# A change to a kernel

A Trainium2 kernel in raw Bass. Each change is traced through the code before it is run; then its result is given, and at the end why.

## The inputs

From the reference program:

~~~python
D_MODEL = 1024
BATCH = 1
SEQ = 512
DEPTH = 1
D_A = D_MODEL
K_A = 3
D_B = D_MODEL
K_B = 31
N_MEM = 256
N_HEADS = 4
HEAD_DIM = D_MODEL // N_HEADS
D_ATT = N_HEADS * HEAD_DIM
N_BRANCH = 3
D_FF = 2816
K_F = 3
EPS = 1e-6
IN_SPLITS = (3 * D_A, 3 * D_A + 2 * D_B, 3 * D_A + 2 * D_B + D_ATT)
D_IN = 3 * D_A + 2 * D_B + D_ATT + N_BRANCH * D_MODEL
N_MIXERS = 4
NEG = -1e30
BIG = 1e30
T5_BUCKETS = 32
T5_MAX_DIST = 128
ATTN_HEADS = 16
HEAD_DIM_2 = D_MODEL // ATTN_HEADS
KV_HEADS = 4
GQA = ATTN_HEADS // KV_HEADS
Q_BLOCK = 128
SWA_WINDOW = 128
RWKV_HEAD = 64
RWKV_HEADS = D_MODEL // RWKV_HEAD
RWKV_LORA_W = 64
RWKV_LORA_A = 64
RWKV_GN_EPS = 64e-5
NSA_CMP_LEN = 32
NSA_CMP_STRIDE = 16
NSA_CMP_HIDDEN = 128
NSA_SEL_LEN = 64
NSA_TOPK = 16
NSA_WINDOW = 512
NSA_SEL_QCHUNK = 64
LRU_WIDTH = 1280
LRU_BLOCKS = 16
LRU_BLOCK = LRU_WIDTH // LRU_BLOCKS
LRU_C = 8.0
CONV_WIDTH = 4
_drawn_inputs = setup_inputs
def setup_inputs(seed=0):
    out = dict(first_inputs(seed))
    for name, value in second_inputs(seed + 1).items():
        if name != "x":
            out[name + "_2"] = value
    return out
def setup_inputs(seed=0):
    import zlib
    import numpy as np
    out = dict(_drawn_inputs(seed))
    spreads = {}
    factors = {'norm_mix_g': 2.859,
     'norm_mem_g': 8.0,
     'b_gate': 8.0,
     'conv_b_bias': 4.177,
     'ln_b_g': 7.733,
     'ln_b_b': 8.0,
     'norm_ffn_g': 4.333,
     'norm_final_g': 2.913,
     'norm_g_2': 5.023,
     'a_sinks_2': 33.825}
    for name, (base, spread) in spreads.items():
        noise = np.random.default_rng([zlib.crc32(name.encode()), seed]).standard_normal(out[name].shape)
        drawn = base * np.exp(spread * noise) if base else spread * noise
        out[name] = __import__('jax').numpy.asarray(drawn.astype(out[name].dtype))
    for name, factor in factors.items():
        out[name] = (out[name] * factor).astype(out[name].dtype)
    return out
~~~

## The kernel

This version passes the check below. Parts that the changes do not touch are left out, as marked.

~~~python
from contextlib import ExitStack
import concourse.bass as bass
from concourse import mybir
F32 = mybir.dt.float32
F32R = mybir.dt.float32r
ALU = mybir.AluOpType
ACT = mybir.ActivationFunctionType
AX_X = mybir.AxisListType.X
P = 128
SEQ = 512
D = 1024
KT = D // P
MEM = 256
# ... lines 14 to 17 left out
EPS = 1e-6
NEG = -1e30
UNIT = KT * P
SLOTS = 4
# ... lines 22 to 31 left out
R_QKV = 47
R_Z = 50
# ... lines 34 to 39 stand in the diff
CONV_ENDS = 3
LN_MEAN = 4
LN_CENTRE = {5: (0, 1), 6: (2, 3), 7: (4, 5), 8: (6, 7)}
LN_TOTAL = 9
LN_ROOT = 10
LN_TILES = {11: (0, 1), 12: (2, 3), 13: (4, 5), 14: (6, 7)}
PARAMS = {}
# ... lines 47 to 52 left out
N_PARAMS = _at
N_MEM, N_X, N_LN, N_FFN, N_FINAL, N_LAST = range(6)
def build(nc, weights, x, mem, params, consts, table, onehot, out):
    with ExitStack() as ctx:
        base = 16512
        top = [0]
        def sb(name, shape, dt, kb=None):
            n = 4
            for v in shape[1:]:
                n *= v
            if kb is None:
                at = TEMPS + top[0]
                top[0] += (n + 31) // 32 * 32
            else:
                at = int(kb * 1024)
            return nc.alloc_sbuf_tensor_at(name, shape, dt, offset=base + at)
        TEMPS = 185 * 1024
        def sem(name):
            return ctx.enter_context(nc.semaphore(name))
# ... lines 72 to 74 left out
        h_high = sb("h_high", [P, KT, SEQ], F32R, 48)
        h_low = sb("h_low", [P, KT, SEQ], F32R, 64)
        long_u = sb("long_u", [P, KT, SEQ + 1], F32, 80)
        x_in = sb("x_in", [P, KT, SEQ], F32, 97)
# ... lines 79 to 96 left out
        x2 = sb("x2", [P, KT, SEQ], F32, 48)
        bias = sb("bias", [P, HEADS_B, 2 * P], F32, 64)
        y_res = sb("y_res", [P, KT, SEQ], F32, 80)
# ... lines 100 to 108 left out
        x3 = sb("x3", [P, KT, SEQ], F32, 129)
        result = sb("result", [P, KT, SEQ], F32, 153)
        probs = sb("probs", [P, 4, 2 * P], F32, 177)
        probs_t = sb("probs_t", [P, 2, SEQ], F32, 181)
        sw_probs = [probs, sb("sw_probs1", [P, 4, 2 * P], F32, 169)]
        sw_probs_t = [probs_t, sb("sw_probs_t1", [P, 2, SEQ], F32, 173)]
        par = sb("par", [P, N_PARAMS], F32)
        ones_sb = sb("ones_sb", [P, P], F32)
        ident_sb = sb("ident_sb", [P, P], F32, 96.25)
        gate = sb("gate", [P, 2, SEQ], F32)
        conv_acc = sb("conv_acc", [P, SEQ], F32)
        conv_sum = sb("conv_sum", [P, SEQ], F32)
# ... lines 121 to 129 stand in the diff
        short_t = gate[:, 1, :]
# ... lines 131 to 137 stand in the diff
        onehot_sb = sb("onehot_sb", [32, 3 * P], F32, 68)
        neg_sb = sb("neg_sb", [HEADS_B, 3 * P], F32, 70)
        ones, ident = ones_sb[:, :], ident_sb[:, :]
        def col(name, j):
            return par[:, bass.ds(j + PARAMS[name], 1)]
        acc = ctx.enter_context(nc.psum_tensor("acc", [P, SLOTS, SEQ], F32))
        side = ctx.enter_context(nc.psum_tensor("side", [P, 4, SEQ], F32))
# ... lines 145 to 154 left out
        par_landed = sem("par_landed")
# ... lines 156 to 158 left out
        sum_cleared = sem("sum_cleared")
# ... lines 160 to 165 stand in the diff
        act_low = sem("act_low")
# ... lines 167 to 205 left out
        gained_squared = sem("gained_squared")
# ... lines 207 to 212 stand in the diff
        sw_step = sem("sw_step")
# ... lines 214 to 218 left out
        sw_turned = sem("sw_turned")
# ... lines 220 to 230 left out
        def at_least(eng, s, n):
            if not isinstance(n, int) or n > 0:
                eng.wait_ge(s, n)
# ... lines 234 to 236 left out
        def take_window(act, it):
            p, n = it // 4, it % 4
            act.wait_ge(sw_pv, 2 * it + 2)
            act.activation(o2[:, 4 * p:4 * p + 4, n * P:(n + 1) * P],
                           acc[:, 2 + it % 2, :].rearrange("p (r c) -> p r c", r=4), ACT.Copy).then_inc(sw_out, 1)
        block = ctx.enter_context(nc.Block())
        @block.sync
        def _(sp):
# ... lines 245 to 248 left out
            for i in range(2):
                sp.dma_start(x_in[:, 4 * i:4 * i + 4, :], x[:, 4 * i:4 * i + 4, :]).then_inc(x_landed[i], 16)
# ... lines 251 to 254 left out
            for j in range(KT):
                sp.wait_ge(result_ready, j + 1)
                sp.dma_start(out[:, j, :], result[:, j, :]).then_inc(stored, 16)
# ... lines 258 to 266 stand in the diff
            pool.dma_start(x1[:, :, :], x).then_inc(x_again, 16)
# ... lines 268 to 281 left out
        def _(act):
# ... lines 283 to 290 left out
            def squares(norm, k, src, width, *waits):
                n = KT * norm + k
                for w in waits:
# ... lines 294 to 302 stand in the diff
                    act.activation(high[:, k, :], part[:, k % 2, 0:width], ACT.Copy).then_inc(act_high, 1)
            def gate_of(m, half, bias_col=None):
                act.wait_ge(unit_done, 4 * m + (2 * half + 1))
                at_least(act, taken[2 * half + 1], m)
                act.activation(gate[:, half, :], acc[:, 2 * half, :], ACT.Sigmoid,
                               bias=0.0 if bias_col is None else bias_col).then_inc(taken[2 * half], 1)
# ... lines 309 to 319 stand in the diff
                    ahead(m, s)
                    if m == 0:
                        for k in (2 * s, 2 * s + 1):
                            squares(N_X, k, x_in[:, k, :], SEQ, (x_landed[k // 4], 16))
                    if m < 2:
                        act.wait_ge(unit_done, 4 * m + s + 1)
                        act.activation(k_mem[:, 4 * m + s, :], acc[:, s, 0:MEM], ACT.Copy).then_inc(taken[s], 1)
                    elif s % 2 == 1:
                        act.wait_ge(unit_done, 4 * m + s + 1)
                        at = 4 * P * (m - 2) + 2 * P * (s // 2)
                        for t in range(2):
# ... lines 331 to 339 stand in the diff
                    if s % 2 == 1:
                        gate_of(m, s // 2)
            with act.Fori(R_Q, R_SHORT) as m:
                for s in range(SLOTS):
                    ahead(m, s)
                    act.wait_ge(unit_done, 4 * m + (s + 1))
                    act.activation(q[:, 4 * m + (s - 4 * R_Q), :], acc[:, s, :], ACT.Copy,
                                   scale=1.0 / 16).then_inc(taken[s], 1)
            def attend(head, stage):
                if stage == 1:
                    act.wait_ge(scores_done, head + 1)
                    act.wait_ge(row_max, head + 1)
                    for t in range(4):
                        act.activation(probs[:, t, :], side[:, t // 2, MEM * (t % 2):MEM * (t % 2) + MEM], ACT.Exp,
                                       bias=small[:, 0, t:t + 1], accum_out=small[:, 1, t:t + 1])\
                           .then_inc(exp_done, 1)
                if stage == 3:
                    act.wait_ge(probs_turned, head + 1)
                    at_least(act, pv_done, head)
                    act.activation(probs_t[:, 0, :], side[:, 2, :], ACT.Copy).then_inc(turned_act, 1)
                if stage == 5:
                    act.wait_ge(pv_done, head + 1)
                    for d in range(2):
                        act.activation(o_high[:, 2 * head + d, :], side[:, d, :], ACT.Copy)\
                           .then_inc(o_high_done, 1)
            def short_body(i):
# ... lines 366 to 371 stand in the diff
                        if tile == 0:
                            act.wait_ge(taken[1], R_SHORT)
                        act.activation(short_c, acc[:, s, :], ACT.Copy).then_inc(taken[s], 1)
                    if what == 2:
# ... lines 376 to 382 stand in the diff
                for s in range(SLOTS):
                    ahead(m, s)
                    if s % 2 == 1:
                        gate_of(m, s // 2, col("gate_b", 2 * m + (s // 2 - 2 * first + KT * branch)))
# ... lines 387 to 395 left out
            def ln_work(m, s):
                i = 4 * (m - R_MIX_C) + s
                if i in LN_CENTRE:
# ... lines 399 to 405 stand in the diff
                                   scale=col("ln_g", k)).then_inc(ln_silu, 1)
                    act.wait_ge(ln_silu, k + 1)
                    act.activation(yb_high[:, k, :], part[:, k % 2, :], ACT.Copy).then_inc(ln_high, 1)
# ... lines 409 to 412 left out
            def residual_round(m, first, norm, src):
                for s in range(SLOTS):
# ... lines 415 to 417 left out
                    at_least(act, square_added, n + (KT * norm - 1))
# ... lines 419 to 425 stand in the diff
                    ahead(m, s)
# ... lines 427 to 430 left out
                    at_least(act, ffn_mul, 2 * m + (half - 2 * R_UP - 1))
                    act.activation(ffn_y[s], acc[:, s, :], ACT.Copy, scale=col("ffn_w", w)).then_inc(ffn_first, 1)
                    if s % 2 == 1:
# ... lines 434 to 436 left out
                        act.activation(f_high[:, j, :], part[:, half, :], ACT.Copy).then_inc(ffn_high, 1)
# ... lines 438 to 440 left out
            def down_body(i):
                for e in range(12):
                    m, s, n = 3 * i + (R_DOWN + e // 4), e % 4, 4 * i + e // 3
                    ahead(m, s)
                    if e % 3 == 2:
                        act.wait_ge(taken[e // 3], i + (R_DOWN + 1))
                        at_least(act, square_added, n + (KT * N_FINAL - 1))
                        act.activation(square[:, e // 3 % 2, :], x2[:, n, :], ACT.Square).then_inc(squared, 1)
                        at_least(act, gained_added, n - 1)
                        act.activation(gate[:, e // 3 % 2, :], x2[:, n, :], ACT.Square, scale=col("g_final", n))\
                           .then_inc(gained_squared, 1)
# ... lines 452 to 459 stand in the diff
                    ahead(m, s)
                    act.wait_ge(unit_done, 4 * m + s + 1)
                    act.activation(q2[:, 4 * (m - R_QKV) + s, :], acc[:, s, :], ACT.Copy, scale=1.0 / 8)\
                       .then_inc(taken[s], 1)
            m = R_QKV + 2
            for s in range(SLOTS):
# ... lines 466 to 469 left out
                if s < 2:
                    act.activation(k2[:, s, :], acc[:, s, :], ACT.Copy).then_inc(taken[s], 1)
                else:
                    for t in range(2):
                        act.activation(v2[:, 2 * t:2 * t + 2, :],
                                       acc[:, 2 + t, :].rearrange("p (a c) -> p a c", a=2), ACT.Copy)\
                           .then_inc(taken[2 + t], 1)
            for m in range(R_Z, R_LAST):
                for s in range(SLOTS):
                    ahead(m, s)
                    act.wait_ge(unit_done, 4 * m + s + 1)
# ... lines 481 to 503 stand in the diff
                    act.activation(o2_high[:, k, :], part[:, k % 2, :], ACT.Copy).then_inc(gated_high, 1)
            take_window(act, KT - 1)
            for k in range(4, KT):
                act.wait_ge(gated, k + 1)
# ... lines 508 to 514 stand in the diff
                        used=None, ready=None):
                bank = s if bank is None else bank
                pe.wait_ge(weight_low, 4 * m + (s + 1))
                if first:
                    at_least(pe, taken[bank], uses(m) if used is None else used)
                for b, k in enumerate(blocks):
                    if ready:
                        pe.wait_ge(ready[0], ready[1] + k + 1)
                    for w, v in ((w_high, 0), (w_high, 1), (w_low, 0)):
                        mm = pe.matmul(acc[:, bank, 0:width], w[:, s, b * P:(b + 1) * P], moving[v][:, k, :],
                                       start=first and b == 0 and w is w_high and v == 0,
                                       stop=last and b == len(blocks) - 1 and w is w_low)
                mm.then_inc(unit_done, 1)
            def two(m, s, moving, ready, width=SEQ):
# ... lines 529 to 531 left out
                for k in range(KT):
                    pe.wait_ge(ready[0], ready[1] + k + 1)
                    for i in range(2):
                        for w, v in ((w_high, 0), (w_high, 1), (w_low, 0)):
                            mm = pe.matmul(acc[:, s + i, 0:width], w[:, s + i, k * P:(k + 1) * P],
                                           moving[v][:, k, :], start=k == 0 and w is w_high and v == 0,
                                           stop=k == KT - 1 and w is w_low)
                        if k == KT - 1:
                            mm.then_inc(unit_done, 1)
            def rows(m, s, still, tiles):
# ... lines 542 to 545 left out
                for t in range(tiles):
                    at = 2 * P * (t % half)
                    for k in range(KT):
                        for v, w in ((0, w_high), (0, w_low), (1, w_high)):
                            mm = pe.matmul(acc[:, s + t // half, at:at + 2 * P], still[v][:, k, t * P:(t + 1) * P],
                                           w[:, s:s + 2, k * P:(k + 1) * P], start=k == 0 and v == 0 and w is w_high,
                                           stop=k == KT - 1 and v == 1)
# ... lines 553 to 570 stand in the diff
            pe.wait_ge(act_low, 2 * KT)
# ... lines 572 to 574 left out
            def attend(head, stage):
                if stage == 0:
                    for s in range(SLOTS):
                        pe.wait_ge(taken[s], R_SHORT)
                    at_least(pe, o_low_done, 2 * head)
                    for t in range(4):
                        for d in range(2):
                            mm = pe.matmul(side[:, t // 2, MEM * (t % 2):MEM * (t % 2) + MEM],
                                           q[:, 2 * head + d, t * P:(t + 1) * P], k_mem[:, 2 * head + d, :],
                                           start=d == 0, stop=d == 1)
                    mm.then_inc(scores_done, 1)
                if stage == 2:
                    pe.wait_ge(probs_ready, 4 * head + 4)
                    at_least(pe, turned_act, head)
                    at_least(pe, turned_dve, head)
                    for t in range(4):
                        for b in range(2):
                            mm = pe.transpose(side[:, 2 + b, t * P:(t + 1) * P], probs[:, t, b * P:(b + 1) * P],
                                              ident)
                    mm.then_inc(probs_turned, 1)
                if stage == 4:
                    pe.wait_ge(turned_act, head + 1)
                    pe.wait_ge(turned_dve, head + 1)
                    for d in range(2):
                        for b in range(2):
                            mm = pe.matmul(side[:, d, :], v_mem[:, b, (2 * head + d) * P:(2 * head + d + 1) * P],
                                           probs_t[:, b, :], start=b == 0, stop=b == 1)
                    mm.then_inc(pv_done, 1)
# ... lines 603 to 614 left out
            for m in range(R_MIX_C, R_MIX_B):
                for s in range(SLOTS):
                    product(m, s, h if s % 2 == 0 else (o_high, o_low))
                    i = 4 * (m - R_MIX_C) + s
                    if i == LN_MEAN:
                        pe.wait_ge(conv_step, 32 * KT)
# ... lines 621 to 626 stand in the diff
            product(R_MIX_B, 3, (yb_high, yb_low))
# ... lines 628 to 631 left out
                product(R_OUT, s, (m_high, m_low))
# ... lines 633 to 638 stand in the diff
            with pe.Fori(R_UP + 1, R_DOWN) as m:
# ... lines 640 to 651 left out
            pe.matmul(side[0:HEADS_B, 2, 0:3 * P], table_sb[:, :], onehot_sb[:, :], start=True, stop=True)\
              .then_inc(strip_done, 1)
# ... lines 654 to 662 stand in the diff
                product(R_QKV + 1, s, xn)
# ... lines 664 to 672 left out
            def scores(step):
                g, p, at, n, blocks = window_of(step)
                at_least(pe, sw_step, 6 * (step - 2) + 4)
                for r in range(4):
                    mm = pe.matmul(side[:, 2 * (step % 2) + r // 2, MEM * (r % 2) + P * blocks[0]:MEM * (r % 2) + MEM],
                                   q2[at:at + 64, 4 * p + r, n * P:(n + 1) * P],
                                   k2[at:at + 64, p, (n - 1 + blocks[0]) * P:(n + 1) * P], start=True, stop=True)
                mm.then_inc(sw_scores, 1)
            def turn(step):
                blocks = window_of(step)[4]
                pe.wait_ge(sw_ready, step + 1)
                at_least(pe, sw_turned_act, step)
# ... lines 685 to 691 stand in the diff
                g, p, at, n, blocks = window_of(step)
                pe.wait_ge(sw_turned_act, step + 1)
                at_least(pe, sw_turned_dve, older(step + 1))
                at_least(pe, sw_out, step // 2 - 1)
                for b in blocks:
                    mm = pe.matmul(acc[at:at + 64, 2 + step // 2 % 2, :], v2[:, n - 1 + b, g * 64:(g + 1) * 64],
                                   sw_probs_t[step % 2][:, b, :], start=b == blocks[0], stop=b == 1)
# ... lines 699 to 712 stand in the diff
            for s in range(2, SLOTS):
                product(R_LAST, s, (o2_high, o2_low))
# ... lines 715 to 720 stand in the diff
                if isinstance(m, int) and m >= ROUNDS:
# ... lines 722 to 727 left out
            def clear_sum(n):
                dve.memset(sum_sq[:, :], 0.0).then_inc(sum_cleared, 1)
            def add_square(norm, k, slot, width=SEQ):
                n = k + KT * norm
                dve.wait_ge(squared, n + 1)
                at_least(dve, square_added, n)
                dve.wait_ge(sum_cleared, norm + 1)
# ... lines 735 to 748 stand in the diff
                dve.tensor_tensor(low[:, k, :], part[:, k % 2, 0:width], high[:, k, :].bitcast(F32), ALU.subtract)\
                   .then_inc(act_low, 1)
            def scale_all(norm, first, src, gain, high, low, width):
                dve.wait_ge(rstd_ready, norm + 1)
                for k in range(KT):
                    at_least(dve, act_low, first + k - 1)
# ... lines 755 to 759 left out
            def conv(tile, ops):
                for n in ops:
# ... lines 762 to 768 left out
                    if n == 0:
                        at_least(dve, conv_step, 32 * tile)
                        dve.tensor_scalar(conv_acc[:, :], long_u[:, tile, 0:SEQ], w, col("long_b", tile),
                                          ALU.mult, ALU.add).then_inc(conv_step, 1)
                    elif shift:
                        dve.wait_ge(conv_step, 32 * tile + n)
                        dve.scalar_tensor_tensor(conv_acc[:, shift:SEQ], long_u[:, tile, 1:SEQ + 1 - shift], w,
                                                 conv_acc[:, shift:SEQ], ALU.mult, ALU.add).then_inc(conv_step, 1)
                    else:
                        dve.wait_ge(conv_step, 32 * tile + n)
                        dve.scalar_tensor_tensor(long_u[:, tile, 1:SEQ + 1], long_u[:, tile, 1:SEQ + 1], w,
                                                 conv_acc[:, :], ALU.mult, ALU.add).then_inc(conv_step, 1)
            dve.memset(sum_sq[:, :], 0.0).then_inc(sum_cleared, 1)
            for k in range(KT):
                add_square(N_MEM, k, k % 2, MEM)
            dve.wait_ge(par_landed, 48)
# ... lines 785 to 788 left out
            for m in range(R_KV, R_LONG):
                for s in range(SLOTS):
                    ahead(m, s)
                    if m == 0:
                        add_square(N_X, 2 * s, 0)
# ... lines 794 to 803 stand in the diff
                    if s % 2 == 1:
# ... lines 805 to 807 left out
                        dve.tensor_tensor(long_u[:, 2 * m + (half - 2 * R_LONG), 1:SEQ + 1], acc[:, s, :],
                                          gate[:, half, :], ALU.mult).then_inc(taken[s], 1)
# ... lines 810 to 821 left out
            def attend(head, stage):
                if stage == 1:
                    dve.wait_ge(scores_done, head + 1)
                    dve.tensor_reduce(small[:, 0, :], side[:, 0:2, :].rearrange("p a (b c) -> p (a b) c", b=2),
                                      AX_X, ALU.max, negate=True).then_inc(row_max, 1)
                if stage == 2:
                    dve.wait_ge(exp_done, 4 * head + 4)
                    dve.reciprocal(small[:, 2, :], small[:, 1, :]).then_inc(recip_rows, 1)
                    dve.wait_ge(recip_rows, head + 1)
                    for t in range(4):
                        dve.tensor_scalar(probs[:, t, :], probs[:, t, :], small[:, 2, t:t + 1], None, ALU.mult)\
                           .then_inc(probs_ready, 1)
                if stage == 3:
                    dve.wait_ge(probs_turned, head + 1)
                    at_least(dve, pv_done, head)
                    dve.tensor_copy(probs_t[:, 1, :], side[:, 3, :]).then_inc(turned_dve, 1)
                if stage == 5:
                    dve.wait_ge(pv_done, head + 1)
                    for d in range(2):
                        dve.wait_ge(o_high_done, 2 * head + (d + 1))
                        dve.tensor_tensor(o_low[:, 2 * head + d, :], side[:, d, :],
                                          o_high[:, 2 * head + d, :].bitcast(F32), ALU.subtract)\
                           .then_inc(o_low_done, 1)
            def short_body(i):
                for e in range(12):
# ... lines 847 to 852 stand in the diff
                        dve.wait_ge(unit_done, 4 * m + (s + 1))
                        at_least(dve, short_step, n)
                        dve.tensor_tensor(short_t, acc[:, s, :], short_c, ALU.mult).then_inc(short_step, 1)
                        dve.wait_ge(short_step, n + 1)
                        dve.tensor_scalar(short_y, short_t, col("short_w", 3 * tile + 2), None, ALU.mult)\
# ... lines 858 to 864 left out
                    if what == 2:
                        dve.wait_ge(unit_done, 4 * m + (s + 1))
                        dve.wait_ge(taken[(s - 1) % 4], m + (1 if s else 0))
                        at_least(dve, short_low, tile - 1)
                        dve.tensor_tensor(part[:, t % 2, :], acc[:, s, :], short_y, ALU.mult).then_inc(short_step, 1)
                        dve.wait_ge(short_step, n + 4)
                        dve.memset(small[:, 5, 0:1], 0.0).then_inc(taken[s], 1)
# ... lines 872 to 878 stand in the diff
            def mix_round(m, first, kind, extra=None):
                for s in range(SLOTS):
                    ahead(m, s)
                    if s % 2 == 1:
# ... lines 883 to 889 left out
                        else:
# ... lines 891 to 896 left out
                            dve.memset(small[:, 5, 0:1], 0.0).then_inc(taken[s], 1)
# ... lines 898 to 903 left out
            def ln_work(m, s):
# ... lines 905 to 908 left out
                if i == LN_MEAN:
                    dve.wait_ge(mean_done, 1)
                    dve.tensor_scalar(mean[:, :], side[:, 2, :], 1.0 / D, None, ALU.mult).then_inc(mean_read, 1)
                    dve.wait_ge(mean_read, 1)
                if i in LN_CENTRE:
                    for k in LN_CENTRE[i]:
                        dve.tensor_tensor(long_u[:, k, 1:SEQ + 1], long_u[:, k, 1:SEQ + 1], mean[:, :],
                                          ALU.subtract).then_inc(centred, 1)
                    for k in LN_CENTRE[i]:
# ... lines 918 to 927 stand in the diff
                    dve.tensor_tensor(yb_low[:, k, :], part[:, k % 2, :], yb_high[:, k, :].bitcast(F32),
# ... lines 929 to 940 left out
            def residual_round(m, first, norm, dst, src):
                for s in range(SLOTS):
# ... lines 943 to 945 left out
                    dve.tensor_tensor(dst[:, n, :], acc[:, s, :], src[:, n, :], ALU.add).then_inc(taken[s], 1)
# ... lines 947 to 951 left out
            def up_round(m):
                for s in range(SLOTS):
# ... lines 954 to 959 left out
                    dve.scalar_tensor_tensor(y[:, 1:SEQ], acc[:, s, 0:SEQ - 1], col("ffn_w", w + 1), y[:, 1:SEQ],
                                             ALU.mult, ALU.add).then_inc(ffn_step, 1)
                    dve.wait_ge(ffn_step, 4 * m + (s + 1 - 4 * R_UP))
                    dve.scalar_tensor_tensor(y[:, 2:SEQ], acc[:, s, 0:SEQ - 2], col("ffn_w", w), y[:, 2:SEQ],
                                             ALU.mult, ALU.add).then_inc(taken[s], 1)
                    if s % 2 == 1:
# ... lines 966 to 968 left out
                        dve.tensor_tensor(part[:, half, :], ffn_y[s - 1], y, ALU.mult).then_inc(ffn_mul, 1)
# ... lines 970 to 989 left out
            dve.memset(sum_gained[:, :], 0.0).then_inc(gained_cleared, 1)
            dve.wait_ge(gained_cleared, 1)
            g_final = par[:, PARAMS["g_final"]:PARAMS["g_final"] + KT]
            g_second = par[:, PARAMS["g_second"]:PARAMS["g_second"] + KT]
            dve.tensor_tensor(gain2[:, :], g_final, g_second, ALU.mult).then_inc(gain2_done, 1)
            down_body(0)
            dve.wait_ge(strip_done, 1)
# ... lines 997 to 1035 stand in the diff
                                             bias[:, 4 * g + r, lo:], 1.0, NEG, ALU.add, ALU.max,
                                             sm[:, 3, r:r + 1]).then_inc(sw_step, 1)
                dve.wait_ge(sw_step, 6 * step + 4)
                sink = par[:, PARAMS["sinks"] + 4 * g:PARAMS["sinks"] + 4 * g + 4]
                dve.tensor_tensor(sm[:, 5, :], sm[:, 3, :], sink, ALU.max).then_inc(sw_step, 1)
                dve.wait_ge(sw_step, 6 * step + 5)
                dve.tensor_scalar(sm[:, 0, :], sm[:, 5, :], -1.0, None, ALU.mult).then_inc(sw_minus, 1)
# ... lines 1043 to 1049 stand in the diff
                dve.reciprocal(sm[:, 4, :], sm[:, 4, :]).then_inc(sw_recip, 1)
                dve.wait_ge(sw_recip, step + 1)
                dve.tensor_tensor(pr[:, :, lo:], pr[:, :, lo:],
                                  sm[:, 4, :].unsqueeze(2).broadcast_to((P, 4, 2 * P - lo)), ALU.mult)\
                   .then_inc(sw_ready, 1)
            def gate_tile(k):
                dve.wait_ge(sw_out, 4 * (k // 4) + 4)
                at_least(dve, gated_low, k - 1)
                dve.tensor_tensor(part[:, k % 2, :], o2[:, k, :], z[:, k, :], ALU.mult).then_inc(gated, 1)
            def gated_low_of(k):
                dve.wait_ge(gated_high, k + 1)
                dve.tensor_tensor(o2_low[:, k, :], part[:, k % 2, :], o2_high[:, k, :].bitcast(F32), ALU.subtract)\
                   .then_inc(gated_low, 1)
# ... lines 1063 to 1068 stand in the diff
                if step % 8 >= 2:
                    dve.wait_ge(sw_turned, step + 1)
                    at_least(dve, sw_pv, step - 1)
                    dve.tensor_copy(sw_probs_t[step % 2][:, 0, :], acc[:, 0, :]).then_inc(sw_turned_dve, 1)
                if step + 1 < 2 * KT:
                    normalised(step + 1)
                if step - 1 in GATE_EARLY:
# ... lines 1076 to 1083 stand in the diff
                    gated_low_of(k - 1)
            gated_low_of(KT - 1)
            for m in range(R_LAST, ROUNDS):
                residual_round(m, R_LAST, N_LAST, x3, y_res)
# ... lines 1088 to 1094 stand in the diff
    exact, buckets, far = 16, 32, 128
# ... lines 1096 to 1105 left out
def kernel(**inputs):
# ... lines 1107 to 1141 left out
    params = np.concatenate([
# ... lines 1143 to 1164 left out
~~~

## The check

Each version is built for the chip and then run in the instruction-level simulator with its race detector on. The run must end, and the outputs must be finite and agree with the reference within bounds. A version can fail by a data race, a semaphore race, a deadlock, NaN or inf, wrong values, a read of memory that it has not written, or a refusal by the build. The simulator fills memory that was never written with NaN and refuses most reads of bytes that still belong to an earlier tile. The race detector takes semaphore waits and drains, with what follows from them, as order. Queue order serves between TensorE's matmuls and transposes, except in the row-tile case below; on another engine it does not order a compute instruction's write after an earlier compute instruction's read, whatever the distance. It also counts as data races, when nothing orders them, two engines on one PSUM bank and 32-partition quadrant, reads included; two matmuls from different row tiles of one tiling mode into one bank and quadrant; and two Pool instructions in which different Q7 cores both read or both write the same 16 partitions, the cores being counted from each operand's start partition. A wait on an engine's compute instruction covers its earlier compute instructions. Most reads of SBUF or PSUM bytes last written under another tensor's name are refused, padding included.

## Change 1, to the kernel above

~~~diff
--- before.py
+++ after.py
@@ -34,6 +34,7 @@
 R_LAST = 52
 ROUNDS = 54
 DOWN_SKIPS = 4
+X_TILES = (6, 7, 9, 10, 11, 13, 14, 15)
 CONV_Q = 6
 CONV_SHORT = 108
 CONV_A = 5
@@ -121,9 +122,11 @@
         part = sb("part", [P, 2, SEQ], F32)
         square = sb("square", [P, 2, SEQ], F32)
         sum_sq = sb("sum_sq", [P, SEQ], F32)
-        rstd = sb("rstd", [P, SEQ], F32)
+        stat_col = sb("stat_col", [P, 8], F32)
+        root_col = sb("root_col", [P, 8], F32)
         small = sb("small", [P, 6, 4], F32)
-        sw_small = [small, sb("sw_small1", [P, 6, 4], F32)]
+        sw_small = [small, sb("sw_small1", [P, 6, 4], F32), sb("sw_small2", [P, 6, 4], F32)]
+        sw_probs.append(gate.rearrange("p a (b c) -> p (a b) c", b=2))
         gain2 = sb("gain2", [P, KT], F32)
         assert TEMPS + top[0] + base <= 229344, TEMPS + top[0] + base - 229344
         short_c = gate[:, 0, :]
@@ -131,7 +134,6 @@
         short_y = square[:, 0, :]
         mean = conv_sum
         sum_gained = conv_sum
-        rstd2 = conv_acc
         ffn_y = [gate[:, 0, :], gate[:, 1, :], conv_acc[:, :], conv_sum[:, :]]
         strip = sb("strip", [HEADS_B, 3 * P], F32, 64)
         table_sb = sb("table_sb", [32, HEADS_B], F32, 66)
@@ -160,6 +162,7 @@
         stat_done = sem("stat_done")
         stat_read = sem("stat_read")
         recip_done = sem("recip_done")
+        root_done = sem("root_done")
         rstd_ready = sem("rstd_ready")
         scaled = sem("scaled")
         act_high = sem("act_high")
@@ -207,6 +210,7 @@
         gained_added = sem("gained_added")
         gained_stat = sem("gained_stat")
         second_step = sem("second_step")
+        root2_done = sem("root2_done")
         rstd2_ready = sem("rstd2_ready")
         y_ready = sem("y_ready")
         sw_scores = sem("sw_scores")
@@ -258,9 +262,6 @@
             sp.wait_ge(stored, 16 * KT)
         @block.gpsimd
         def _(pool):
-            pool.dma_start(par[:, :], params).then_inc(par_landed, 16)
-            pool.dma_start(ones, consts[:, 0:P]).then_inc(par_landed, 16)
-            pool.dma_start(ident, consts[:, P:2 * P]).then_inc(par_landed, 16)
             pool.memset(long_u[:, :, 0:1], 0.0).then_inc(pads_set, 1)
             pool.memset(conv_sum[:, :], 0.0).then_inc(pads_set, 1)
             pool.wait_ge(ln_low, KT)
@@ -294,9 +295,9 @@
                     act.wait_ge(*w)
                 at_least(act, square_added, n - 1)
                 act.activation(square[:, k % 2, 0:width], src, ACT.Square).then_inc(squared, 1)
-            def root(norm, width):
+            def root(norm):
                 act.wait_ge(recip_done, norm + 1)
-                act.activation(rstd[:, 0:width], rstd[:, 0:width], ACT.Sqrt).then_inc(rstd_ready, 1)
+                act.activation(root_col[:, 0:4], stat_col[:, 0:4], ACT.Sqrt).then_inc(root_done, 1)
             def high_tiles(first, high, width):
                 for k in range(KT):
                     act.wait_ge(scaled, first + k + 1)
@@ -309,11 +310,14 @@
             def x_high(k):
                 act.wait_ge(scaled, KT + k + 1)
                 act.activation(h_high[:, k, :], part[:, k % 2, :], ACT.Copy).then_inc(act_high, 1)
+            act.dma_start(ones, consts[:, 0:P]).then_inc(par_landed, 16)
+            act.dma_start(ident, consts[:, P:2 * P]).then_inc(par_landed, 16)
+            act.dma_start(par[:, :], params).then_inc(par_landed, 16)
             for k in range(KT):
                 squares(N_MEM, k, mem_in[:, k, :], MEM, (mem_landed[k // 4], 16))
             round_high(0, 0)
             round_high(0, 1)
-            root(N_MEM, MEM)
+            root(N_MEM)
             high_tiles(0, mem_high, MEM)
             for m in range(R_KV, R_LONG):
                 for s in range(SLOTS):
@@ -331,9 +335,9 @@
                             act.activation(v_mem[:, t, at:at + 2 * P], acc[:, s - 1 + t, 0:2 * P], ACT.Copy)\
                                .then_inc(taken[s - 1 + t], 1)
                     if m == 1 and s == 0:
-                        root(N_X, SEQ)
-                    if m in (1, 2):
-                        x_high(4 * (m - 1) + s)
+                        root(N_X)
+                    if 4 * m + s in X_TILES:
+                        x_high(X_TILES.index(4 * m + s))
             with act.Fori(R_LONG, R_Q) as m:
                 for s in range(SLOTS):
                     ahead(m, s)
@@ -366,6 +370,7 @@
                 for e in range(12):
                     m, s, tile, what = 3 * i + (R_SHORT + e // 4), e % 4, 4 * i + e // 3, e % 3
                     ahead(m, s)
+                    attend(2 * i + e // 6, e % 6)
                     if what == 0:
                         act.wait_ge(unit_done, 4 * m + (s + 1))
                         at_least(act, short_step, 4 * tile - 3)
@@ -376,7 +381,6 @@
                         act.wait_ge(short_step, 4 * tile + 4)
                         act.activation(ya_high[:, tile, :], part[:, e // 3 % 2, :], ACT.Copy)\
                            .then_inc(short_high, 1)
-                    attend(2 * i + e // 6, e % 6)
             for i in range(2):
                 short_body(i)
             def mix_round(m, first, branch, extra=None):
@@ -399,7 +403,7 @@
                     for k in LN_CENTRE[i]:
                         squares(N_LN, k, long_u[:, k, 1:SEQ + 1], SEQ, (centred, k + 1))
                 if i == LN_ROOT:
-                    root(N_LN, SEQ)
+                    root(N_LN)
                 for k in LN_TILES.get(i, ()):
                     act.wait_ge(ln_scaled, k + 1)
                     act.activation(part[:, k % 2, :], part[:, k % 2, :], ACT.Silu, bias=col("ln_b", k),
@@ -419,7 +423,7 @@
                     act.activation(square[:, s % 2, :], src[:, n, :], ACT.Square).then_inc(squared, 1)
             with act.Fori(R_OUT, R_UP) as m:
                 residual_round(m, R_OUT, N_FFN, x1)
-            root(N_FFN, SEQ)
+            root(N_FFN)
             high_tiles(2 * KT, h_high, SEQ)
             def up_round(m):
                 for s in range(SLOTS):
@@ -452,8 +456,8 @@
             for i in range(2):
                 down_body(i)
             act.wait_ge(second_step, 2)
-            act.activation(rstd2[:, :], rstd2[:, :], ACT.Sqrt, scale=float(D)).then_inc(rstd2_ready, 1)
-            root(N_FINAL, SEQ)
+            act.activation(root_col[:, 4:8], stat_col[:, 4:8], ACT.Sqrt, scale=float(D)).then_inc(root2_done, 1)
+            root(N_FINAL)
             high_tiles(3 * KT, xn_high, SEQ)
             for m in range(R_QKV, R_QKV + 2):
                 for s in range(SLOTS):
@@ -481,23 +485,23 @@
                     act.activation(z[:, 4 * (m - R_Z) + s, :], acc[:, s, :], ACT.Silu).then_inc(taken[s], 1)
             def exps(step):
                 lo = 0 if step % 8 >= 2 else P
-                pr, sm = sw_probs[step % 2], sw_small[step % 2]
+                pr, sm = sw_probs[step % 3], sw_small[step % 3]
                 act.wait_ge(sw_minus, step + 1)
                 act.wait_ge(sw_step, 6 * step + 6)
                 for r in range(4):
                     act.activation(pr[:, r, lo:], pr[:, r, lo:], ACT.Exp, bias=sm[:, 0, r:r + 1],
                                    accum_out=sm[:, 1, r:r + 1]).then_inc(sw_exp, 1)
                 act.activation(sm[:, 2, :], sm[:, 2, :], ACT.Exp).then_inc(sw_exp, 1)
-            exps(0)
-            exps(1)
+            for step in range(3):
+                exps(step)
             for step in range(2 * KT):
                 act.wait_ge(sw_turned, step + 1)
                 at_least(act, sw_pv, step - 1)
                 act.activation(sw_probs_t[step % 2][:, 1, :], acc[:, 1, :], ACT.Copy).then_inc(sw_turned_act, 1)
                 if step % 2 == 1 and step > 1:
                     take_window(act, step // 2 - 1)
-                if step + 2 < 2 * KT:
-                    exps(step + 2)
+                if step + 3 < 2 * KT:
+                    exps(step + 3)
                 if step in GATE_EARLY:
                     k = GATE_EARLY[step]
                     act.wait_ge(gated, k + 1)
@@ -508,7 +512,7 @@
                 act.activation(o2_high[:, k, :], part[:, k % 2, :], ACT.Copy).then_inc(gated_high, 1)
             for m in range(R_LAST, ROUNDS):
                 residual_round(m, R_LAST, N_LAST, x3)
-            root(N_LAST, SEQ)
+            root(N_LAST)
         @block.tensor
         def _(pe):
             def product(m, s, moving, width=SEQ, blocks=range(KT), bank=None, first=True, last=True,
@@ -553,18 +557,29 @@
                 mm.then_inc(unit_done, 2)
             def total(norm, width):
                 pe.wait_ge(square_added, KT * (norm + 1))
-                pe.matmul(side[:, 3, 0:width], ones, sum_sq[:, 0:width], start=True, stop=True)\
-                  .then_inc(stat_done, 1)
+                for t in range(width // P):
+                    mm = pe.matmul(side[:, 3, t:t + 1], sum_sq[:, t * P:(t + 1) * P], ones[:, 0:1],
+                                   start=True, stop=True)
+                mm.then_inc(stat_done, 1)
+            def spread(norm, width):
+                pe.wait_ge(root_done, norm + 1)
+                for t in range(width // P):
+                    mm = pe.matmul(side[:, 3, t * P:(t + 1) * P], root_col[:, t:t + 1].broadcast_to((P, P)), ident,
+                                   start=True, stop=True)
+                mm.then_inc(rstd_ready, 1)
             h = (h_high, h_low)
             memory = (mem_high, mem_low)
             pe.wait_ge(par_landed, 48)
             total(N_MEM, MEM)
+            spread(N_MEM, MEM)
             two(0, 0, memory, (act_low, 0), MEM)
             for s in range(2, SLOTS):
                 product(0, s, memory, MEM)
             total(N_X, SEQ)
             for s in range(SLOTS):
                 product(1, s, memory, MEM)
+                if s == 1:
+                    spread(N_X, SEQ)
             for m in range(R_KV + 2, R_LONG):
                 for s in (0, 2):
                     rows(m, s, memory, 2)
@@ -621,6 +636,8 @@
                         pe.matmul(side[:, 2, :], ones, conv_sum[:, :], start=True, stop=True).then_inc(mean_done, 1)
                     if i == LN_TOTAL:
                         total(N_LN, SEQ)
+                    if i == LN_ROOT:
+                        spread(N_LN, SEQ)
             product(R_MIX_B, 0, h)
             product(R_MIX_B, 1, (yb_high, yb_low), ready=(ln_low, 0))
             product(R_MIX_B, 2, h)
@@ -633,6 +650,7 @@
             for s in range(SLOTS):
                 product(R_OUT + 1, s, (m_high, m_low))
             total(N_FFN, SEQ)
+            spread(N_FFN, SEQ)
             two(R_UP, 0, h, (act_low, 2 * KT))
             for s in range(2, SLOTS):
                 product(R_UP, s, h)
@@ -654,9 +672,18 @@
             down_body(1)
             total(N_FINAL, SEQ)
             pe.wait_ge(gained_added, KT)
-            pe.matmul(side[:, 2, :], ones, sum_gained[:, :], start=True, stop=True).then_inc(gained_stat, 1)
+            for t in range(SEQ // P):
+                mm = pe.matmul(side[:, 2, t:t + 1], sum_gained[:, t * P:(t + 1) * P], ones[:, 0:1],
+                               start=True, stop=True)
+            mm.then_inc(gained_stat, 1)
+            pe.wait_ge(root2_done, 1)
+            for t in range(SEQ // P):
+                mm = pe.matmul(side[:, 2, t * P:(t + 1) * P], root_col[:, 4 + t:5 + t].broadcast_to((P, P)), ident,
+                               start=True, stop=True)
+            mm.then_inc(rstd2_ready, 1)
             xn = (xn_high, xn_low)
             two(R_QKV, 0, xn, (act_low, 3 * KT))
+            spread(N_FINAL, SEQ)
             for s in range(2, SLOTS):
                 product(R_QKV, s, xn)
             for s in range(SLOTS):
@@ -685,7 +712,7 @@
                 at_least(pe, sw_turned_dve, older(step))
                 for b in blocks:
                     for r in range(4):
-                        mm = pe.transpose(acc[:, b, r * P:(r + 1) * P], sw_probs[step % 2][:, r, b * P:(b + 1) * P],
+                        mm = pe.transpose(acc[:, b, r * P:(r + 1) * P], sw_probs[step % 3][:, r, b * P:(b + 1) * P],
                                           ident)
                 mm.then_inc(sw_turned, 1)
             def outputs(step):
@@ -699,14 +726,14 @@
                 mm.then_inc(sw_pv, 1)
             for s in range(SLOTS):
                 pe.wait_ge(taken[s], uses(R_Z))
-            scores(0)
-            scores(1)
+            for step in range(3):
+                scores(step)
             for s in range(SLOTS):
                 pe.wait_ge(taken[s], uses(R_LAST))
             for step in range(2 * KT):
                 turn(step)
-                if step + 2 < 2 * KT:
-                    scores(step + 2)
+                if step + 3 < 2 * KT:
+                    scores(step + 3)
                 outputs(step)
             pe.wait_ge(sw_out, KT)
             two(R_LAST, 0, (o2_high, o2_low), (gated_low, 0))
@@ -715,6 +742,7 @@
             for s in range(SLOTS):
                 product(R_LAST + 1, s, (o2_high, o2_low))
             total(N_LAST, SEQ)
+            spread(N_LAST, SEQ)
         @block.vector
         def _(dve):
             def take_low(m, s):
@@ -735,14 +763,15 @@
                 dve.tensor_tensor(sum_sq[:, 0:width], sum_sq[:, 0:width], square[:, slot, 0:width], ALU.add)\
                    .then_inc(square_added, 1)
             def mean_square(norm, width):
+                n = width // P
                 dve.wait_ge(stat_done, norm + 1)
-                dve.tensor_scalar(rstd[:, 0:width], side[:, 3, 0:width], 1.0 / D, EPS, ALU.mult, ALU.add)\
+                dve.tensor_scalar(stat_col[:, 0:n], side[:, 3, 0:n], 1.0 / D, EPS, ALU.mult, ALU.add)\
                    .then_inc(stat_read, 1)
                 dve.wait_ge(stat_read, norm + 1)
-                dve.reciprocal(rstd[:, 0:width], rstd[:, 0:width]).then_inc(recip_done, 1)
+                dve.reciprocal(stat_col[:, 0:n], stat_col[:, 0:n]).then_inc(recip_done, 1)
                 clear_sum(norm + 1)
             def scale_tile(first, k, src, gain, width):
-                dve.scalar_tensor_tensor(part[:, k % 2, 0:width], src, col(gain, k), rstd[:, 0:width],
+                dve.scalar_tensor_tensor(part[:, k % 2, 0:width], src, col(gain, k), side[:, 3, 0:width],
                                          ALU.mult, ALU.mult).then_inc(scaled, 1)
             def low_tile(first, k, high, low, width):
                 dve.wait_ge(act_high, first + k + 1)
@@ -794,10 +823,11 @@
                         add_square(N_X, 2 * s + 1, 1)
                     if m == 1 and s == 0:
                         mean_square(N_X, SEQ)
+                    if 4 * m + s in X_TILES:
+                        k = X_TILES.index(4 * m + s)
                         dve.wait_ge(rstd_ready, N_X + 1)
-                    if m in (1, 2):
-                        scale_tile(KT, 4 * (m - 1) + s, x_in[:, 4 * (m - 1) + s, :], "g_mix", SEQ)
-                        low_tile(KT, 4 * (m - 1) + s, h_high, h_low, SEQ)
+                        scale_tile(KT, k, x_in[:, k, :], "g_mix", SEQ)
+                        low_tile(KT, k, h_high, h_low, SEQ)
             with dve.Fori(R_LONG, R_Q) as m:
                 for s in range(SLOTS):
                     ahead(m, s)
@@ -847,6 +877,7 @@
                     m, s, t, what = 3 * i + (R_SHORT + e // 4), e % 4, e // 3, e % 3
                     tile = 4 * i + t
                     ahead(m, s)
+                    attend(2 * i + e // 6, e % 6)
                     n = 4 * tile
                     if what == 1:
                         dve.wait_ge(taken[(s - 1) % 4], m + (1 if s else 0))
@@ -872,7 +903,6 @@
                         dve.wait_ge(short_high, tile + 1)
                         dve.tensor_tensor(ya_low[:, tile, :], part[:, t % 2, :], ya_high[:, tile, :].bitcast(F32),
                                           ALU.subtract).then_inc(short_low, 1)
-                    attend(2 * i + e // 6, e % 6)
                     conv_by(8 * CONV_Q + (12 * i + e + 1) * CONV_SHORT // 24)
             for i in range(2):
                 short_body(i)
@@ -918,10 +948,11 @@
                         add_square(N_LN, k, k % 2)
                 if i == LN_ROOT:
                     mean_square(N_LN, SEQ)
+                if i == LN_ROOT + 1:
                     dve.wait_ge(rstd_ready, N_LN + 1)
                 for k in LN_TILES.get(i, ()):
                     at_least(dve, ln_low, k - 1)
-                    dve.tensor_tensor(part[:, k % 2, :], long_u[:, k, 1:SEQ + 1], rstd[:, :], ALU.mult)\
+                    dve.tensor_tensor(part[:, k % 2, :], long_u[:, k, 1:SEQ + 1], side[:, 3, :], ALU.mult)\
                        .then_inc(ln_scaled, 1)
                 for k in LN_TILES.get(i, ()):
                     dve.wait_ge(ln_high, k + 1)
@@ -997,39 +1028,44 @@
             dve.tensor_tensor(strip[:, :], side[0:HEADS_B, 2, 0:3 * P], neg_sb[:, :], ALU.add).then_inc(strip_ready, 1)
             down_body(1)
             dve.wait_ge(stat_done, N_FINAL + 1)
-            dve.tensor_scalar(rstd[:, :], side[:, 3, :], 1.0 / D, EPS, ALU.mult, ALU.add).then_inc(stat_read, 1)
+            dve.tensor_scalar(stat_col[:, 0:4], side[:, 3, 0:4], 1.0 / D, EPS, ALU.mult, ALU.add)\
+               .then_inc(stat_read, 1)
             dve.wait_ge(stat_read, N_FINAL + 1)
             dve.wait_ge(gained_stat, 1)
-            dve.scalar_tensor_tensor(rstd2[:, :], rstd[:, :], EPS * D, side[:, 2, :], ALU.mult, ALU.add)\
-               .then_inc(second_step, 1)
+            dve.scalar_tensor_tensor(stat_col[:, 4:8], stat_col[:, 0:4], EPS * D, side[:, 2, 0:4],
+                                     ALU.mult, ALU.add).then_inc(second_step, 1)
             dve.wait_ge(second_step, 1)
-            dve.reciprocal(rstd2[:, :], rstd2[:, :]).then_inc(second_step, 1)
-            dve.reciprocal(rstd[:, :], rstd[:, :]).then_inc(recip_done, 1)
+            dve.reciprocal(stat_col[:, 4:8], stat_col[:, 4:8]).then_inc(second_step, 1)
+            dve.reciprocal(stat_col[:, 0:4], stat_col[:, 0:4]).then_inc(recip_done, 1)
             clear_sum(N_FINAL + 1)
             dve.wait_ge(gain2_done, 1)
             dve.wait_ge(rstd2_ready, 1)
             for k in range(KT):
                 at_least(dve, act_low, 3 * KT + k - 1)
-                dve.scalar_tensor_tensor(part[:, k % 2, :], x2[:, k, :], gain2[:, k:k + 1], rstd2[:, :],
+                dve.scalar_tensor_tensor(part[:, k % 2, :], x2[:, k, :], gain2[:, k:k + 1], side[:, 2, :],
                                          ALU.mult, ALU.mult).then_inc(scaled, 1)
                 if k:
                     low_tile(3 * KT, k - 1, xn_high, xn_low, SEQ)
             low_tile(3 * KT, KT - 1, xn_high, xn_low, SEQ)
-            dve.wait_ge(rstd_ready, N_FINAL + 1)
             for m in range(R_QKV, R_LAST):
                 for s in range(SLOTS):
                     ahead(m, s)
                     k = 4 * (m - R_QKV) + s
-                    if k < KT:
-                        dve.scalar_tensor_tensor(y_res[:, k, :], x2[:, k, :], col("g_final", k), rstd[:, :],
+                    if k == 0:
+                        continue
+                    if k == 1:
+                        dve.wait_ge(rstd_ready, N_FINAL + 1)
+                    if k <= KT:
+                        k -= 1
+                        dve.scalar_tensor_tensor(y_res[:, k, :], x2[:, k, :], col("g_final", k), side[:, 3, :],
                                                  ALU.mult, ALU.mult).then_inc(y_ready, 1)
             dve.wait_ge(bias_landed, 16)
             def biased(step):
                 g, n = 2 * (step // 8) + step % 2, step % 8 // 2
                 lo = 0 if n else P
-                pr, sm = sw_probs[step % 2], sw_small[step % 2]
+                pr, sm = sw_probs[step % 3], sw_small[step % 3]
                 dve.wait_ge(sw_scores, step + 1)
-                at_least(dve, sw_turned, step - 1)
+                at_least(dve, sw_turned, step - 2)
                 for r in range(4):
                     at = MEM * (r % 2)
                     dve.tensor_tensor_reduce(pr[:, r, lo:], side[:, 2 * (step % 2) + r // 2, at + lo:at + MEM],
@@ -1043,7 +1079,7 @@
                 dve.tensor_tensor(sm[:, 2, :], sink, sm[:, 5, :], ALU.subtract).then_inc(sw_step, 1)
             def normalised(step):
                 lo = 0 if step % 8 >= 2 else P
-                pr, sm = sw_probs[step % 2], sw_small[step % 2]
+                pr, sm = sw_probs[step % 3], sw_small[step % 3]
                 dve.wait_ge(sw_exp, 5 * step + 5)
                 dve.tensor_tensor(sm[:, 4, :], sm[:, 1, :], sm[:, 2, :], ALU.add).then_inc(sw_sum, 1)
                 dve.wait_ge(sw_sum, step + 1)
@@ -1063,6 +1099,7 @@
             biased(0)
             biased(1)
             normalised(0)
+            biased(2)
             for s in range(SLOTS):
                 dve.wait_ge(taken[s], uses(R_LAST))
             for step in range(2 * KT):
@@ -1076,8 +1113,8 @@
                     gated_low_of(GATE_EARLY[step - 1])
                 if step in GATE_EARLY:
                     gate_tile(GATE_EARLY[step])
-                if step + 2 < 2 * KT:
-                    biased(step + 2)
+                if step + 3 < 2 * KT:
+                    biased(step + 3)
             for k in range(4, KT):
                 gate_tile(k)
                 if k > 4:
@@ -1088,7 +1125,7 @@
             mean_square(N_LAST, SEQ)
             dve.wait_ge(rstd_ready, N_LAST + 1)
             for k in range(KT):
-                dve.scalar_tensor_tensor(result[:, k, :], x3[:, k, :], col("g_last", k), rstd[:, :],
+                dve.scalar_tensor_tensor(result[:, k, :], x3[:, k, :], col("g_last", k), side[:, 3, :],
                                          ALU.mult, ALU.mult).then_inc(result_ready, 1)
 def distance_columns():
     import numpy as np
~~~

### Trace

1. The hunks in order.
- Constants: `X_TILES`, eight trip numbers.
- Buffers: `rstd` [P,512] goes. `stat_col` and `root_col` [P,8] come, with a third `sw_small` and a third `sw_probs` that views `gate`. `rstd2` goes.
- Semaphores: `root_done`, `root2_done`.
- Pool: the three `par_landed` DMAs move to the Scalar queue.
- Scalar: `root` works on `root_col[:, 0:4]` and `stat_col[:, 0:4]`. X tiles are rescheduled, `attend` moves earlier in the trip, and `exps` runs three ahead.
- Tensor: `total` makes [P,1] columns in `side` bank 3, `spread` broadcasts them over that bank and increments `rstd_ready`, the gained sum does the same in bank 2, and `scores` runs three ahead.
- Vector: `mean_square` works on `stat_col[:, 0:n]`, scaling reads `side[:, 3, :]` or `side[:, 2, :]`, `y_res` shifts one trip, and `biased` runs three ahead.

2. Space. 2048 bytes go with `rstd`; 32 + 32 + 96 come. The total falls, so the assert on TEMPS is safe.

3. Parameters. Three DMAs of 16 still bring `par_landed` to 48, and PE waits for 48 before `total(N_MEM, MEM)`. `ident` sits at 96.25 KB; `long_u` ends at 80 KB + 16416 bytes, about 96.03 KB. PE's wait covers the earlier first use of `ident`.

4. Column arithmetic. `matmul(side[:, 3, t:t+1], sum_sq[:, t*P:(t+1)*P], ones[:, 0:1])` computes lhsT.T @ rhs, so partition p of column t holds the sum for token 128t+p. `spread` uses a stationary operand equal to `root_col[k, t]` in every column and `ident` as moving, so out[m, n] = root_col[n, t]. This is the wanted row broadcast. Each matmul has `start=True` and nothing accumulates; the Trainium skill says under PSUM that such a start clears bits over the bank but leaves the data, so the earlier columns survive.

5. The first norm by hand, N_MEM with width MEM = 256. `total(N_MEM, MEM)` runs t in range(2) and writes `side[:, 3, 0:2]`. `mean_square(N_MEM, ...)` has `n = width // P`. With width 256, n = 2, so `dve.tensor_scalar(stat_col[:, 0:n], side[:, 3, 0:n], ...)` and the reciprocal write columns 0 and 1 only. Its call stands in left-out lines, but PE writes just two columns; with n = 4 Vector would instead read `side` columns 2 and 3, which this norm never wrote.

6. The Scalar side of the same norm: `root(N_MEM)` waits `recip_done` >= 1, then issues `act.activation(root_col[:, 0:4], stat_col[:, 0:4], ACT.Sqrt)`. It reads four columns. Who writes `stat_col[:, 2:4]` before this? The name is new in this diff, so unchanged lines cannot write it. The writers in the diff are `mean_square`, the N_FINAL block for 0:4, and the second step for 4:8. The first four-column write is `mean_square(N_X, SEQ)`, which follows in Vector's round 1. Could Scalar run after it? Vector's N_X statistic waits on `stat_done` >= 2, from `total(N_X)`, which follows `spread(N_MEM)` on PE, and that waits `root_done` >= 1, which this very activation increments. So columns 2 and 3 are unwritten on every schedule.

7. Does any other buffer lie under those bytes? `stat_col` takes its place from the bump region at TEMPS = 185 KB, after `sum_sq`; the printed fixed buffers end at `probs_t`, 185 KB. Bytes of another name would also be refused. The two columns hold the NaN fill, and `spread(N_MEM, MEM)` uses columns 0 and 1 only. The result would therefore not carry the NaN, but the read itself is of memory never written.

8. Bank 3 reuse. `total(N_X)` overwrites bank 3 after `square_added` >= 16. Those N_X adds stand after the memory scaling in Vector's printed loop order, so the wait covers the reads of `side[:, 3, 0:256]`. `root_col` for N_X is rewritten after `recip_done` >= 2, which follows `stat_done` 2 and so the earlier spread.

9. X trips. `mean_square(N_X)` is at 4m+s = 4, and `spread(N_X)` follows `product(1, 1)`. The first Vector wait on `rstd_ready` is at trip 6, after `ahead` for trip 6. No cycle appears among the printed lines.

10. LN. `total` at i = 9, `mean_square` at 10, `spread` after PE's product 10, Vector waits at 11. `mean` uses bank 2 and bank 3 stays untouched up to i = 14 in the printed lines.

11. Final norm. `stat_col[:, 0:4]` is read by the second step before its reciprocal, on the same engine and issued earlier. No wait stands between that read and the in-place reciprocal directly, but `dve.wait_ge(second_step, 1)` does cover it. `rstd2_ready` follows PE's spread into bank 2.

12. Does `scores(1)`, which writes banks 2 and 3, meet the `y_res` reads of `side[:, 3, :]`? The last read is at round 49, s = 0. PE's printed waits are on `taken`, raised by Scalar; products of later rounds wait on `weight_low` from Vector's `ahead`, but how far `ahead` reaches and where `scores` falls are left out. This remains undecided, and in any case far later.

13. Three-deep window. `scores(3)` waits `sw_step` >= 10, so `biased(1)` has read banks 2 and 3. `biased(3)` rewrites `probs` after `sw_turned` >= 1, when `turn(0)` is done. The third slot, `gate`, keeps its own tensor name under the rearranged view. These counts agree.

14. Moved `attend`. Stage 1 at e = 1 needs PE's stage 0 at e = 0; stage 5 at e = 5 needs PE's stage 4 at e = 4. The producers precede by a trip, so no cycle is visible.

15. Weighing. The certain fault, on the first norm and on every schedule, is the Scalar read of `stat_col[:, 2:4]` before any write. The cause is a read of never-written memory. The `scores(1)` question is only possible and comes much later. The forecast is a failure by an unwritten read.

Verdict before the run: it reads memory that it has not written, or goes out of bounds (chance of passing: 6 in 100).

### Result

The version read memory that it had not written, or went out of bounds.

~~~text
RuntimeError: Attempt to read data for sbuf tensor stat_col_104 (id: 61) accessed memory that's partially uninitialized
~~~

## Trying a fix

Steps 5 and 6 of the trace found this fault: the message's `stat_col` (104 and 61 are its label and id) is partially written by the first `mean_square`, two columns, while `root(N_MEM)` reads four. A repair can give `root` that norm's column count; widening the writer would only read unwritten `side` columns.

~~~diff
--- before.py
+++ after.py
@@ -296,7 +296,7 @@
                 at_least(act, square_added, n - 1)
                 act.activation(square[:, k % 2, 0:width], src, ACT.Square).then_inc(squared, 1)
-            def root(norm):
+            def root(norm, n=SEQ // P):
                 act.wait_ge(recip_done, norm + 1)
-                act.activation(root_col[:, 0:4], stat_col[:, 0:4], ACT.Sqrt).then_inc(root_done, 1)
+                act.activation(root_col[:, 0:n], stat_col[:, 0:n], ACT.Sqrt).then_inc(root_done, 1)
             def high_tiles(first, high, width):
                 for k in range(KT):
@@ -318,5 +318,5 @@
             round_high(0, 0)
             round_high(0, 1)
-            root(N_MEM)
+            root(N_MEM, MEM // P)
             high_tiles(0, mem_high, MEM)
             for m in range(R_KV, R_LONG):
~~~

With `MEM // P` = 2 the first root reads only the two columns that `mean_square` wrote, and `spread(N_MEM, MEM)` uses only those two. Every later norm has width 512 and keeps four. No semaphore count or byte of space changes. The risk is a later fault that this stop hid: the meeting of `scores(1)` with the `y_res` reads of bank 3, or an order in left-out lines around the moved `attend`. The printed counts agree, so passing is likelier. Chance of passing: 77 in 100.

The patched version passed the check.

The run confirms that the unwritten read is gone and that no later fault stood behind it in the check; the patched version was not run on a chip. The patch cures the fault: the first root takes the two columns written, without an added wait, and gives up neither overlap nor any part of the change. "Every later norm has width 512" rests for `N_FFN` on a left-out `mean_square` call, though `total(N_FFN, SEQ)` is printed.

## Why change 1 failed

The deciding rule is the check's: most reads of memory never written are refused, and an activation such as this `Sqrt` on `stat_col` is among them. Before the change `root(norm, width)` sliced `rstd[:, 0:width]`, the very slice that `mean_square` wrote. On a chip the stray columns would reach only `root_col[:, 2:4]`, which the memory spread skips and the next `root` rewrites before `spread(N_X, SEQ)`; the code shows the output untouched (not run on a chip).

The trace in hindsight. The forecast was right, and steps 5 and 6 decided it. Step 12 counts the last `y_res` read well: with `k = 4 * (m - R_QKV) + s` and `R_QKV` 47, the last `y_res` read is at k = 8, which is m = 49, s = 0. Step 5 used a `mean_square` call in left-out lines, but both readings of `n` end in an unwritten read. But step 12 is false where it says that the place of `scores` is left out: the diff prints its calls after PE's `pe.wait_ge(taken[s], uses(R_Z))`, and only what `uses` returns and the PE lines 664 to 672 are left out. The first half of step 11's sentence on the in-place reciprocal is wrong too: `dve.wait_ge(second_step, 1)` does stand between that read and the reciprocal, as the second half grants. Step 8 leaned on the left-out call that scales the memory tiles, steps 9 and 12 on the unseen `ahead`, and step 14 on PE's left-out calls of `attend`. The patched version keeps the lines doubted in step 12, so that doubt is settled for the check, not for a chip.

To carry over. When a full-width buffer becomes a few statistic columns, compare the column count of each reader with that of its writer for every width in use, the shorter memory norm included.
